# A change to a kernel

A Trainium2 kernel in Tile for eight cores. Each change is traced through the code before it is run; then its result is given, and at the end why.

## The inputs

From the reference program:

~~~python
D_MODEL = 1024
BATCH = 1
SEQ = 256
DEPTH = 2
N_META = 16
D_CONV = D_MODEL // 2
CONV_WIDTH = 3
D_ATTN = D_MODEL - D_CONV
ATTN_HEAD_DIM = 64
N_ATTN_HEADS = D_ATTN // (2 * ATTN_HEAD_DIM)
QK_W = N_ATTN_HEADS * 2 * ATTN_HEAD_DIM
V_W = N_ATTN_HEADS * 2 * ATTN_HEAD_DIM
D_IN = 3 * D_CONV + 2 * QK_W + V_W
ROPE_THETA = 10000.0
Q_BLOCK = 128
D_FF_DENSE = 2816
N_EXPERTS = 8
TOP_K = 2
D_FF_EXPERT = 3584
N_DENSE_LAYERS = (DEPTH + 1) // 2
N_MOE_LAYERS = DEPTH // 2
LN_EPS = 1e-5
RMS_EPS = 1e-5
DEEPNORM_ALPHA = (2 * DEPTH) ** 0.25
DEEPNORM_BETA = (8 * DEPTH) ** -0.25
kernel_name = 'hybrid_conv_diffattn_deepnorm_moe'
_drawn_inputs = setup_float32
def setup_float32(seed: int = 0) -> dict:
    key = jax.random.key(0)
    ks = jax.random.split(key, 26)
    f32 = jnp.float32
    def nrm(k, shape, s):
        return jax.random.normal(k, shape, f32) * s
    def gain(k, shape):
        return 1.0 + 0.01 * jax.random.normal(k, shape, f32)
    return {
        'x': nrm(ks[0], (BATCH, SEQ, D_MODEL), 1.0),
        'meta_tokens': nrm(ks[1], (N_META, D_MODEL), 1.0),
        'ln_emb_g': gain(ks[2], (D_MODEL,)),
        'ln_emb_b': nrm(ks[3], (D_MODEL,), 0.01),
        'w_in': nrm(ks[4], (DEPTH, D_MODEL, D_IN), D_MODEL ** -0.5),
        'conv_w': nrm(ks[5], (DEPTH, CONV_WIDTH, D_CONV), CONV_WIDTH ** -0.5),
        'lambda_q1': nrm(ks[6], (DEPTH, ATTN_HEAD_DIM), 0.1),
        'lambda_k1': nrm(ks[7], (DEPTH, ATTN_HEAD_DIM), 0.1),
        'lambda_q2': nrm(ks[8], (DEPTH, ATTN_HEAD_DIM), 0.1),
        'lambda_k2': nrm(ks[9], (DEPTH, ATTN_HEAD_DIM), 0.1),
        'subln_g': gain(ks[10], (DEPTH, 2 * ATTN_HEAD_DIM)),
        'w_out': nrm(ks[11], (DEPTH, D_MODEL, D_MODEL), D_MODEL ** -0.5 * DEEPNORM_BETA),
        'ln_mix_g': gain(ks[12], (DEPTH, D_MODEL)),
        'ln_mix_b': nrm(ks[13], (DEPTH, D_MODEL), 0.01),
        'ln_ffn_g': gain(ks[14], (DEPTH, D_MODEL)),
        'ln_ffn_b': nrm(ks[15], (DEPTH, D_MODEL), 0.01),
        'w_gate_dense': nrm(ks[16], (N_DENSE_LAYERS, D_MODEL, D_FF_DENSE), D_MODEL ** -0.5),
        'w_up_dense': nrm(ks[17], (N_DENSE_LAYERS, D_MODEL, D_FF_DENSE), D_MODEL ** -0.5),
        'w_down_dense': nrm(ks[18], (N_DENSE_LAYERS, D_FF_DENSE, D_MODEL), D_FF_DENSE ** -0.5 * DEEPNORM_BETA),
        'w_router': nrm(ks[19], (N_MOE_LAYERS, D_MODEL, N_EXPERTS), D_MODEL ** -0.5),
        'w_gate_moe': nrm(ks[20], (N_MOE_LAYERS, N_EXPERTS, D_MODEL, D_FF_EXPERT), D_MODEL ** -0.5),
        'w_up_moe': nrm(ks[21], (N_MOE_LAYERS, N_EXPERTS, D_MODEL, D_FF_EXPERT), D_MODEL ** -0.5),
        'w_down_moe': nrm(ks[22], (N_MOE_LAYERS, N_EXPERTS, D_FF_EXPERT, D_MODEL), D_FF_EXPERT ** -0.5 * DEEPNORM_BETA),
    }
def setup_float32(seed=0):
    import zlib
    import numpy as np
    out = dict(_drawn_inputs(seed))
    spreads = {}
    factors = {'ln_emb_g': 2.888,
     'lambda_q2': 4.388,
     'subln_g': 46.884,
     'ln_mix_g': 2.835,
     'ln_mix_b': 2.772,
     'ln_ffn_g': 2.853,
     'ln_ffn_b': 2.758}
    for name, (base, spread) in spreads.items():
        noise = np.random.default_rng([zlib.crc32(name.encode()), seed]).standard_normal(out[name].shape)
        drawn = base * np.exp(spread * noise) if base else spread * noise
        out[name] = __import__('jax').numpy.asarray(drawn.astype(out[name].dtype))
    for name, factor in factors.items():
        out[name] = (out[name] * factor).astype(out[name].dtype)
    return out
def setup_inputs():
    return {k: jnp.asarray(v).astype(jnp.bfloat16) for k, v in setup_float32(0).items()}
~~~

## The kernel

This version passes the check below.

~~~python
import math
import ml_dtypes
import numpy as np
from concourse import bass, mybir
F32 = mybir.dt.float32
BF = mybir.dt.bfloat16
HF = mybir.dt.float16
I32 = mybir.dt.int32
ALU = mybir.AluOpType
ACTF = mybir.ActivationFunctionType
AX = mybir.AxisListType
NM = 16
T = 272
D = 1024
KT = 8
FF = 352
FE = 3584
NFT = 28
EPS = 1e-5
ALPHA = 4.0 ** 0.25
GROUPS = [list(range(8))]
ALLC = ("core_a", "core_b", "hbm")
def input_shard_spec():
    return {
        "x": (None, ALLC, None),
        "meta_tokens": (ALLC, None),
        "conv_w": (None, None, ALLC),
        "w_out": (None, None, ALLC),
        "w_gate_dense": (None, None, ALLC),
        "w_up_dense": (None, None, ALLC),
        "w_down_dense": (None, ALLC, None),
        "w_gate_moe": (None, ALLC, None, None),
        "w_up_moe": (None, ALLC, None, None),
        "w_down_moe": (None, ALLC, None, None),
    }
def _tables():
    inv = 1.0 / (10000.0 ** (np.arange(0, 64, 2, dtype=np.float64) / 64))
    pos = np.arange(T, dtype=np.float64)
    ang = np.concatenate([inv, inv])[:, None] * pos[None, :]
    cos = np.tile(np.cos(ang), (2, 1))
    sin = np.tile(np.sin(ang), (2, 1))
    iota = np.tile(np.arange(256, dtype=np.float64)[None, :], (128, 1))
    half = []
    for h in range(2):
        qpos = np.concatenate([8 * h + np.arange(8), 16 + 128 * h + np.arange(128)])
        msk = np.where(np.arange(T)[None, :] <= (16 + 128 * h + np.arange(128))[:, None], 0.0, -1e30)
        mm = np.zeros((128, 16))
        mm[:8] = np.where(np.arange(16)[None, :] <= (8 * h + np.arange(8))[:, None], 0.0, -1e30)
        half.append(np.concatenate([cos[:, qpos] * 0.125, sin[:, qpos] * 0.125, msk, mm], axis=1))
    hconst = np.stack(half).astype(np.float32)
    ident = np.eye(128)
    perm = np.zeros((128, 128))
    for m in range(128):
        if m % 64 < 32:
            perm[m + 32, m] = -1.0
        else:
            perm[m - 32, m] = 1.0
    upper = np.triu(np.ones((128, 128)), 1)
    ones = np.ones((128, 128))
    bconst = ident.astype(ml_dtypes.bfloat16)
    sconst = np.concatenate([ident, upper, ones, ones / 1024.0], axis=1).astype(np.float16)
    fconst = np.concatenate([cos, sin, iota, ident, perm, ones / 128.0], axis=1).astype(np.float32)
    return fconst, hconst, bconst, sconst
def kernel(tc, ins, outs):
    nc = tc.nc
    V, S, P, G, SP = nc.vector, nc.scalar, nc.tensor, nc.gpsimd, nc.sync
    out = outs[0]
    pid = nc.sync.partition_id()
    pidv = nc.vector.partition_id()
    halfv = pidv % 2
    halfs = pid % 2
    grp = pid // 2
    fconst, hconst, bconst, sconst = _tables()
    fdr = nc.inline_tensor(fconst, name="tab_f")
    hdr = nc.inline_tensor(hconst, name="tab_h")
    bdr = nc.inline_tensor(bconst, name="tab_b")
    sdr = nc.inline_tensor(sconst, name="tab_s")
    import contextlib
    es = contextlib.ExitStack()
    cp = es.enter_context(tc.sbuf_pool(name="consts", bufs=1))
    ap = es.enter_context(tc.sbuf_pool(name="acts", bufs=1))
    mp_ = es.enter_context(tc.sbuf_pool(name="wmoe", bufs=1))
    es1 = contextlib.ExitStack()
    wp = es1.enter_context(tc.sbuf_pool(name="weights", bufs=1))
    fp1 = es1.enter_context(tc.sbuf_pool(name="phase1", bufs=1))
    pp = es.enter_context(tc.psum_pool(name="ps", bufs=1))
    def ps(shape, dtype=F32, tag="b"):
        bufs = {"b": 8}[tag]
        return pp.tile(shape, dtype, tag=tag, bufs=bufs, name="ps_" + tag)
    xt = fp1.tile([34, D], BF, tag="sm", name="xt")
    SP.dma_start(out=xt[0:2, :], in_=ins["meta_tokens"][:, :])
    SP.dma_start(out=xt[2:34, :], in_=ins["x"][0])
    identb = cp.tile([128, 128], BF, name="identb")
    S.dma_start(out=identb[:], in_=bdr[:, :])
    hcs = cp.tile([128, 4, 128], HF, name="hcs")
    S.dma_start(out=hcs[:], in_=sdr[:].rearrange("p (a b) -> p a b", a=4))
    ident, upper, ones, o1024 = (hcs[:, i, :] for i in range(4))
    vr = cp.tile([96, 128], BF, name="vr")
    V.memset(vr[:], 0.0)
    S.dma_start(out=vr[0:8, :], in_=ins["ln_emb_g"].rearrange("(k p) -> k p", p=128))
    S.dma_start(out=vr[8:16, :], in_=ins["ln_emb_b"].rearrange("(k p) -> k p", p=128))
    for i, n in enumerate(["ln_mix_g", "ln_mix_b", "ln_ffn_g", "ln_ffn_b"]):
        S.dma_start(out=vr[16 + 16 * i:32 + 16 * i, :], in_=ins[n].rearrange("l (k p) -> (l k) p", p=128))
    S.dma_start(out=vr[80:82, :], in_=ins["subln_g"][:, :])
    S.dma_start(out=vr[82:88, 0:64], in_=ins["conv_w"].rearrange("l k c -> (l k) c"))
    epst = cp.tile([128, 1], F32, name="epst")
    V.memset(epst[:], EPS)
    lamr = fp1.tile([128, 4, 128], BF, tag="f272", bufs=5, name="lamr")
    for i, n in enumerate(["lambda_q1", "lambda_k1", "lambda_q2", "lambda_k2"]):
        S.dma_start(out=lamr[:, i, :], in_=ins[n].rearrange("l d -> (l d)").unsqueeze(0).broadcast_to([128, 128]))
    hc = cp.tile([128, 560], F32, name="hc")
    fc = cp.tile([128, 1184], F32, name="fc")
    wrt = cp.tile([128, KT, 8], BF, name="wrt")
    wr32 = cp.tile([128, KT, 8], F32, name="wr32")
    w_in = ins["w_in"]
    def load_win(l):
        src = w_in[l].rearrange("(k p) e -> p k e", p=128)
        t = wp.tile([128, KT, 576], BF, tag="win", name=f"win{l}")
        SP.dma_start(out=t[:, :, 0:128], in_=src[:, :, bass.ds(grp * 128 + 2048, 128)])
        SP.dma_start(out=t[:, :, 128:256], in_=src[:, :, bass.ds(grp * 128 + 1536, 128)])
        SP.dma_start(out=t[:, :, 256:384], in_=src[:, :, bass.ds(grp * 128 + 2560, 128)])
        SP.dma_start(out=t[:, :, 384:448], in_=src[:, :, bass.ds(pid * 64 + 512, 64)])
        SP.dma_start(out=t[:, :, 448:512], in_=src[:, :, bass.ds(pid * 64 + 1024, 64)])
        SP.dma_start(out=t[:, :, 512:576], in_=src[:, :, bass.ds(pid * 64, 64)])
        return t
    def load_wout(l):
        wc = wp.tile([64, 8, 128], BF, tag="woutc", name=f"woutc{l}")
        wa = wp.tile([128, 4, 128], BF, tag="wouta", name=f"wouta{l}")
        SP.dma_start(out=wc[:], in_=ins["w_out"][l, 0:512, :].rearrange("(j p) c -> p j c", p=64))
        SP.dma_start(out=wa[:], in_=ins["w_out"][l, 512:1024, :].rearrange("(j p) c -> p j c", p=128))
        return wc, wa
    SP.dma_start(out=hc[:], in_=hdr[bass.ds(halfs, 1)].rearrange("a p f -> (a p) f"))
    SP.dma_start(out=fc[:], in_=fdr[:, :])
    win0 = load_win(0)
    wout0 = load_wout(0)
    SP.dma_start(out=wrt[:], in_=ins["w_router"][0].rearrange("(k p) e -> p k e", p=128))
    cosk, sink, iota, identf, perm, o128 = fc[:, 0:272], fc[:, 272:544], fc[:, 544:800], fc[:, 800:928], fc[:, 928:1056], fc[:, 1056:1184]
    cosq, sinq, msk, mskm = hc[:, 0:136], hc[:, 136:272], hc[:, 272:544], hc[:, 544:560]
    ffp = wp
    wgd = ffp.tile([128, KT, FF], BF, name="wgd")
    wud = ffp.tile([128, KT, FF], BF, name="wud")
    wdd = ffp.tile([128, 3, D], BF, name="wdd")
    SP.dma_start(out=wgd[:], in_=ins["w_gate_dense"][0].rearrange("(k p) f -> p k f", p=128))
    SP.dma_start(out=wud[:], in_=ins["w_up_dense"][0].rearrange("(k p) f -> p k f", p=128))
    SP.dma_start(out=wdd[:, 0:2, :], in_=ins["w_down_dense"][0, 0:256, :].rearrange("(k p) f -> p k f", p=128))
    SP.dma_start(out=wdd[0:96, 2, :], in_=ins["w_down_dense"][0, 256:352, :])
    vps = ps([128, 88], BF)
    P.transpose(vps[:], vr[0:88, :], identb[0:88, 0:88])
    vec = cp.tile([128, 88], F32, name="vec")
    V.tensor_copy(vec[:], vps[:])
    def gb(i, l):
        return vec[:, 16 + 32 * i + 8 * l:24 + 32 * i + 8 * l], vec[:, 32 + 32 * i + 8 * l:40 + 32 * i + 8 * l]
    lsc = fp1.tile([128, 128], F32, tag="f272", bufs=5, name="lsc")
    lsum = cp.tile([128, 4], F32, name="lsum")
    for j in range(2):
        V.tensor_tensor(lsc[:], lamr[:, 2 * j, :], lamr[:, 2 * j + 1, :], ALU.mult)
        V.tensor_reduce(lsum[:, 2 * j:2 * j + 2], lsc[:].rearrange("p (l d) -> p l d", l=2), AX.X, ALU.add)
    lex = cp.tile([128, 4], F32, name="lex")
    S.activation(lex[:], lsum[:], ACTF.Exp)
    nlam = cp.tile([128, 2], F32, name="nlam")
    V.tensor_tensor(nlam[:], lex[:, 2:4], lex[:, 0:2], ALU.subtract)
    linit = [0.8 - 0.6 * math.exp(-0.3 * l) for l in range(2)]
    for l in range(2):
        V.tensor_scalar(nlam[:, l:l + 1], nlam[:, l:l + 1], -linit[l], None, ALU.add)
    sg = cp.tile([128, 2], F32, name="sg")
    for l in range(2):
        V.tensor_scalar(sg[:, l:l + 1], vec[:, 80 + l:81 + l], 1.0 - linit[l], None, ALU.mult)
    def exchange(shared, parts, **kw):
        with tc.collective(replica_groups=GROUPS, shared_outs=[t[:] for t in shared], sems=1) as cc:
            (r,) = cc.sems
            inc = 0
            for o, i, k in parts:
                inc += cc.remote_dma_broadcast_einops(o, i, remote_sem=r, **k)
            cc.wait_inc(r, inc, acquire=[t[:] for t in shared])
    def gather_hT(hbs, l):
        pat = dict(repeat="R p k t -> S p k (R t)")
        hTs, parts = [], []
        for i, hb in enumerate(hbs):
            hT = fp1.tile([128, KT, T], HF, tag=f"hT{i}", name=f"hT{i}_{l}")
            parts += [(hT[:, :, 16:272], hb[:, :, 2:34], pat), (hT[:, :, 0:16], hb[:, :, 0:2], pat)]
            hTs.append(hT)
        exchange(hTs, parts)
        return hTs
    def layer_norm(s, n, g, b, nm, terms=1, dt=HF):
        st = ap.tile([128, KT, 2, 34], HF, tag="st", name="st" + nm)
        V.tensor_scalar(st[:, :, 0, 0:n], s, 0.0625, None, ALU.mult)
        S.activation(st[:, :, 1, 0:n], s, ACTF.Square, scale=0.0625)
        mp = ps([128, 2, n])
        for k in range(KT):
            P.matmul(mp[:], o1024, st[:, k, :, 0:n], start=k == 0, stop=k == KT - 1)
        m2 = ap.tile([128, 3, 34], F32, tag="m2", name="m2" + nm)
        V.tensor_copy(m2[:, 2, 0:n], mp[:, 0, :])
        V.tensor_tensor(m2[:, 0, 0:n], m2[:, 2, 0:n], m2[:, 2, 0:n], ALU.mult)
        V.tensor_tensor(m2[:, 0, 0:n], mp[:, 1, :], m2[:, 0, 0:n], ALU.subtract)
        S.activation(m2[:, 1, 0:n], m2[:, 0, 0:n], ACTF.Ln, bias=epst[:], scale=256.0)
        S.activation(m2[:, 1, 0:n], m2[:, 1, 0:n], ACTF.Exp, scale=-0.5)
        h = ap.tile([128, KT, 34], F32, tag="h", bufs=2, name="h" + nm)
        t1 = ap.tile([128, KT, 34], F32, tag="t1", name="t1" + nm)
        hb = ap.tile([128, KT, 34], dt, tag="hb", name="hb" + nm)
        bcm = m2[:, 2, 0:n].unsqueeze(1).broadcast_to([128, KT, n])
        bcr = m2[:, 1, 0:n].unsqueeze(1).broadcast_to([128, KT, n])
        V.scalar_tensor_tensor(t1[:, :, 0:n], bcm, -16.0, s, ALU.mult, ALU.add)
        V.tensor_tensor(t1[:, :, 0:n], t1[:, :, 0:n], bcr, ALU.mult)
        V.tensor_tensor(t1[:, :, 0:n], t1[:, :, 0:n], g.unsqueeze(2).broadcast_to([128, KT, n]), ALU.mult)
        V.tensor_tensor(hb[:, :, 0:n], t1[:, :, 0:n], b.unsqueeze(2).broadcast_to([128, KT, n]), ALU.add)
        G.tensor_tensor(h[:, :, 0:n], t1[:, :, 0:n], b.unsqueeze(2).broadcast_to([128, KT, n]), ALU.add)
        if terms == 1:
            return h, [hb]
        hl = ap.tile([128, KT, 34], dt, tag="hl", name="hl" + nm)
        V.tensor_tensor(t1[:, :, 0:n], t1[:, :, 0:n], b.unsqueeze(2).broadcast_to([128, KT, n]), ALU.add)
        V.tensor_tensor(hl[:, :, 0:n], t1[:, :, 0:n], hb[:, :, 0:n], ALU.subtract)
        return h, [hb, hl]
    xp = ps([128, KT, 34], BF)
    for k in range(KT):
        P.transpose(xp[:, k, :], xt[:, 128 * k:128 * k + 128], identb[0:34, 0:34])
    sx = ap.tile([128, KT, 34], F32, tag="s", name="sx")
    V.tensor_copy(sx[:], xp[:])
    h, hb = layer_norm(sx[:], 34, vec[:, 0:8], vec[:, 8:16], "e", terms=2)
    wgc = [mp_.tile([128, KT, 512], BF, offset=16384 * c, name=f"wgc{c}") for c in range(7)]
    wuc = [mp_.tile([128, KT, 512], BF, offset=16384 * c + 8192, name=f"wuc{c}") for c in range(7)]
    srcg = ins["w_gate_moe"][0, 0].rearrange("(k p) f -> p k f", p=128)
    srcu = ins["w_up_moe"][0, 0].rearrange("(k p) f -> p k f", p=128)
    srcd = ins["w_down_moe"][0, 0].rearrange("(k p) f -> p k f", p=128)
    def mixer(l, h, hb, win, wout):
        nq0 = 8 if l == 0 else 0
        hTs = gather_hT(hb, f"m{l}")
        hqs = []
        for i, hT in enumerate(hTs):
            hq = fp1.tile([128, KT, 136], HF, tag=f"hq{i}", name=f"hq{i}_{l}")
            if nq0:
                V.tensor_copy(hq[:, :, 0:8], hT[:, :, bass.ds(halfv * 8, 8)])
            V.tensor_copy(hq[:, :, 8:136], hT[:, :, bass.ds(halfv * 128 + 16, 128)])
            hqs.append(hq)
        def proj(out_, w0, w1, xs, lo=0):
            for k in range(KT):
                for i, x in enumerate(xs):
                    P.matmul(out_, win[:, k, w0:w1], x[:, k, lo:], start=k == 0 and i == 0, stop=k == KT - 1 and i == len(xs) - 1)
        kp = ps([128, T])
        proj(kp[:], 0, 128, hTs)
        q0 = 8 - nq0
        qp = ps([128, 136])
        proj(qp[:, q0:136], 128, 256, hqs, q0)
        kb = fp1.tile([128, T], F32, tag="kb", name=f"kb{l}")
        S.copy(kb[:], kp[:])
        qb = fp1.tile([128, 136], F32, tag="qb", name=f"qb{l}")
        S.copy(qb[:, q0:136], qp[:, q0:136])
        krp = ps([128, T])
        P.matmul(krp[:], perm, kb[:], start=True, stop=True)
        qrp = ps([128, 136])
        P.matmul(qrp[:, q0:136], perm, qb[:, q0:136], start=True, stop=True)
        kt1 = fp1.tile([128, T], F32, tag="f272", bufs=5, name=f"kt1{l}")
        kt2 = fp1.tile([128, T], F32, tag="f272", bufs=5, name=f"kt2{l}")
        kT = fp1.tile([128, T], F32, tag="kT", name=f"kT{l}")
        V.tensor_tensor(kt1[:], kp[:], cosk, ALU.mult)
        V.tensor_tensor(kt2[:], krp[:], sink, ALU.mult)
        V.tensor_tensor(kT[:], kt1[:], kt2[:], ALU.add)
        qt1 = fp1.tile([128, 136], F32, tag="qt1", name=f"qt1{l}")
        qt2 = fp1.tile([128, 136], F32, tag="qt2", name=f"qt2{l}")
        qT = fp1.tile([128, 136], F32, tag="qT", name=f"qT{l}")
        V.tensor_tensor(qt1[:, q0:], qp[:, q0:136], cosq[:, q0:], ALU.mult)
        V.tensor_tensor(qt2[:, q0:], qrp[:, q0:136], sinq[:, q0:], ALU.mult)
        V.tensor_tensor(qT[:, q0:], qt1[:, q0:], qt2[:, q0:], ALU.add)
        scs = []
        for c in range(2):
            sp_ = ps([128, T])
            P.matmul(sp_[:], qT[64 * c:64 * c + 64, 8:136], kT[64 * c:64 * c + 64, :], start=True, stop=True)
            scs.append(sp_)
        if nq0:
            smp = [ps([8, 16]) for _ in range(2)]
            for c in range(2):
                P.matmul(smp[c][:], qT[64 * c:64 * c + 64, 0:8], kT[64 * c:64 * c + 64, 0:16], start=True, stop=True)
        vb = fp1.tile([128, 3, 128], F32, tag="vb", name=f"vb{l}")
        ktl = [(0, 128), (128, 256), (256, 272)]
        for j, (a, b) in enumerate(ktl):
            vp = ps([128, 128])
            for k in range(KT):
                for i, x in enumerate(hTs):
                    P.matmul(vp[0:b - a, :], x[:, k, a:b], win[:, k, 256:384], start=k == 0 and i == 0, stop=k == KT - 1 and i == len(hTs) - 1)
            S.copy(vb[0:b - a, j, :], vp[0:b - a, :])
        sm = fp1.tile([128, 2, T], F32, tag="sm", name=f"sm{l}")
        mx = fp1.tile([128, 2], F32, tag="mx", name=f"mx{l}")
        nmx = fp1.tile([128, 2], F32, tag="nmx", name=f"nmx{l}")
        pr = sm
        den = fp1.tile([128, 2], F32, tag="den", name=f"den{l}")
        rc = fp1.tile([128, 2], F32, tag="rc", name=f"rc{l}")
        for c in range(2):
            V.tensor_tensor(sm[:, c, :], scs[c][:], msk, ALU.add)
            V.tensor_reduce(mx[:, c:c + 1], sm[:, c, :], AX.X, ALU.max)
            V.tensor_scalar(nmx[:, c:c + 1], mx[:, c:c + 1], -1.0, None, ALU.mult)
            S.activation(pr[:, c, :], sm[:, c, :], ACTF.Exp, bias=nmx[:, c:c + 1], accum_out=den[:, c:c + 1])
        V.reciprocal(rc[:], den[:])
        V.tensor_tensor(rc[:, 1:2], rc[:, 1:2], nlam[:, l:l + 1], ALU.mult)
        at = fp1.tile([128, T], F32, tag="f272", bufs=5, name=f"at{l}")
        ab = fp1.tile([128, T], F32, tag="ab", name=f"ab{l}")
        V.tensor_scalar(at[:], pr[:, 0, :], rc[:, 0:1], None, ALU.mult)
        V.scalar_tensor_tensor(ab[:], pr[:, 1, :], rc[:, 1:2], at[:], ALU.mult, ALU.add)
        aT = fp1.tile([128, 3, 136], F32, tag="aT", name=f"aT{l}")
        atp = ps([128, 3, 128], F32)
        for j, (a, b) in enumerate(ktl):
            P.transpose(atp[0:b - a, j, :], ab[:, a:b], identf)
        V.tensor_copy(aT[:, 0:2, 8:136], atp[:, 0:2, :])
        V.tensor_copy(aT[0:16, 2, 8:136], atp[0:16, 2, :])
        op = ps([128, 136])
        if nq0:
            smm = fp1.tile([8, 2, 16], F32, name="smm")
            mm8 = fp1.tile([8, 8], F32, name="mm8")
            for c in range(2):
                V.tensor_tensor(smm[:, c, :], smp[c][:], mskm[0:8, :], ALU.add)
            V.tensor_reduce(mm8[:, 0:2], smm[:], AX.X, ALU.max)
            V.tensor_tensor(smm[:], smm[:], mm8[:, 0:2].unsqueeze(2).broadcast_to([8, 2, 16]), ALU.subtract)
            S.activation(smm[:], smm[:], ACTF.Exp)
            V.tensor_reduce(mm8[:, 2:4], smm[:], AX.X, ALU.add)
            V.reciprocal(mm8[:, 4:6], mm8[:, 2:4])
            V.tensor_tensor(mm8[:, 5:6], mm8[:, 5:6], nlam[0:8, l:l + 1], ALU.mult)
            amt = fp1.tile([8, 16], F32, name="amt")
            amb = fp1.tile([8, 16], F32, name="amb")
            V.tensor_scalar(amt[:], smm[:, 0, :], mm8[:, 4:5], None, ALU.mult)
            V.scalar_tensor_tensor(amb[:], smm[:, 1, :], mm8[:, 5:6], amt[:], ALU.mult, ALU.add)
            amp = ps([16, 8], F32)
            P.transpose(amp[:], amb[:], identf[0:8, 0:8])
            V.tensor_copy(aT[0:16, 0, 0:8], amp[:])
            P.matmul(op[:, 0:8], vb[0:16, 0, :], aT[0:16, 0, 0:8], start=True, stop=True)
        for j, (a, b) in enumerate(ktl):
            P.matmul(op[:, 8:136], vb[0:b - a, j, :], aT[0:b - a, j, 8:136], start=j == 0, stop=j == 2)
        osq = fp1.tile([128, 136], F32, tag="osq", name=f"osq{l}")
        S.activation(osq[:, q0:], op[:, q0:136], ACTF.Square)
        rp = ps([128, 136])
        P.matmul(rp[:, q0:136], o128, osq[:, q0:], start=True, stop=True)
        rs = fp1.tile([128, 136], F32, tag="rs", name=f"rs{l}")
        S.activation(rs[:, q0:], rp[:, q0:136], ACTF.Ln, bias=epst[:])
        S.activation(rs[:, q0:], rs[:, q0:], ACTF.Exp, scale=-0.5)
        ma = fp1.tile([128, 2, 136], HF, tag="ma", name=f"ma{l}")
        V.scalar_tensor_tensor(rs[:, q0:], op[:, q0:136], sg[:, l:l + 1], rs[:, q0:], ALU.mult, ALU.mult)
        V.tensor_copy(ma[:, 0, q0:], rs[:, q0:])
        V.tensor_tensor(ma[:, 1, q0:], rs[:, q0:], ma[:, 0, q0:], ALU.subtract)
        chp = ps([128, T])
        proj(chp[:], 384, 512, hTs)
        bp = ps([64, T])
        proj(bp[:], 512, 576, hTs)
        hh = fp1.tile([64, T], F32, tag="f272", bufs=5, name=f"hh{l}")
        S.copy(hh[:], chp[64:128, :])
        cv = fp1.tile([64, 2 + T], F32, tag="cv", name=f"cv{l}")
        V.memset(cv[:, 0:2], 0.0)
        V.tensor_tensor(cv[:, 2:274], chp[0:64, :], hh[:], ALU.mult)
        n0 = 0 if l == 0 else 16
        cy = fp1.tile([64, T], F32, tag="f272", bufs=5, name=f"cy{l}")
        cm = fp1.tile([64, 2, T], HF, tag="cm", name=f"cm{l}")
        cw = [vec[0:64, 82 + 3 * l + j:83 + 3 * l + j] for j in range(3)]
        V.tensor_scalar(cy[:, n0:], cv[:, n0:272], cw[0], None, ALU.mult)
        V.scalar_tensor_tensor(cy[:, n0:], cv[:, n0 + 1:273], cw[1], cy[:, n0:], ALU.mult, ALU.add)
        V.scalar_tensor_tensor(cy[:, n0:], cv[:, n0 + 2:274], cw[2], cy[:, n0:], ALU.mult, ALU.add)
        V.tensor_tensor(cy[:, n0:], cy[:, n0:], bp[:, n0:], ALU.mult)
        V.tensor_copy(cm[:, 0, n0:], cy[:, n0:])
        V.tensor_tensor(cm[:, 1, n0:], cy[:, n0:], cm[:, 0, n0:], ALU.subtract)
        cT = [ap.tile([64, 8, T], HF, tag=t, name=f"cT{t}{l}") for t in ("part", "rv")]
        exchange(cT, [(cT[i][:, :, n0:272], cm[:, i, n0:], dict(repeat="R p t -> S p R t")) for i in range(2)])
        mT = fp1.tile([128, 8, 2, 136], HF, tag="mT", name=f"mT{l}")
        exchange([mT], [(mT[:, :, :, q0:136], ma[:, :, q0:], dict(repeat="R p h t -> S p R h t"))])
        wc, wa = wout
        nt = T - n0
        def outproj(dst, ca, cb, ma_, mb_):
            for j in range(8):
                for i in range(2):
                    P.matmul(dst, wc[:, j, :], cT[i][:, j, ca:cb], start=j == 0 and i == 0, stop=False)
            for g in range(4):
                for i in range(2):
                    P.matmul(dst, wa[:, g, :], mT[:, 2 * g:2 * g + 2, i, ma_:mb_], start=False, stop=g == 3 and i == 1)
        yp = ps([128, 256])
        outproj(yp[:], 16, 272, 8, 136)
        if nq0:
            ypm = ps([128, 16])
            outproj(ypm[:], 0, 16, 0, 8)
        ysb = fp1.tile([128, T], F32, tag="f272", bufs=5, name=f"ysb{l}")
        V.tensor_copy(ysb[:, 16:], yp[:])
        if nq0:
            S.copy(ysb[:, 0:16], ypm[:])
        pat = dict(rearrange="R p (S t) -> S p R t")
        n = 34 if l == 0 else 32
        yr = ap.tile([128, 8, 34], F32, tag="yr", name=f"yr{l}")
        parts = [(yr[:, :, 2:34], ysb[:, 16:272], pat)]
        if nq0:
            parts.append((yr[:, :, 0:2], ysb[:, 0:16], pat))
        exchange([yr], parts)
        s = ap.tile([128, KT, 34], F32, tag="s", name=f"smix{l}")
        o = 34 - n
        V.scalar_tensor_tensor(s[:, :, 0:n], h[:, :, o:34], ALPHA, yr[:, :, o:34], ALU.mult, ALU.add)
        gg, bb = gb(0, l)
        return layer_norm(s[:, :, 0:n], n, gg, bb, f"m{l}", terms=2 - l)
    h, hb = mixer(0, h, hb, win0, wout0)
    hTs = gather_hT(hb, "f")
    fts = [(0, 128), (128, 256), (256, 352)]
    av = fp1.tile([128, 3, 2, T], HF, name="av")
    def gproj(dst, w, a, b):
        for k in range(KT):
            for i, x in enumerate(hTs):
                P.matmul(dst, w[:, k, a:b], x[:, k, :], start=k == 0 and i == 0, stop=k == KT - 1 and i == 1)
    for i, (a, b) in enumerate(fts):
        m = b - a
        gp_, up_ = ps([128, T]), ps([128, T])
        gproj(gp_[0:m, :], wgd, a, b)
        gproj(up_[0:m, :], wud, a, b)
        th = fp1.tile([128, T], F32, tag="f272", bufs=5, name="th")
        S.activation(th[0:m], gp_[0:m, :], ACTF.Silu)
        V.tensor_tensor(th[0:m], th[0:m], up_[0:m, :], ALU.mult)
        S.copy(av[0:m, i, 0, :], th[0:m])
        V.tensor_tensor(av[0:m, i, 1, :], th[0:m], av[0:m, i, 0, :], ALU.subtract)
    parts_ = [fp1.tile([128, KT, T], HF, tag=f"hT{i}", name=f"part{i}") for i in range(2)]
    for m in range(KT):
        dp = ps([128, T])
        for i, (a, b) in enumerate(fts):
            for t in range(2):
                P.matmul(dp[:], wdd[0:b - a, i, 128 * m:128 * m + 128], av[0:b - a, i, t, :], start=i == 0 and t == 0, stop=i == 2 and t == 1)
        S.copy(parts_[0][:, m, :], dp[:])
        V.tensor_tensor(parts_[1][:, m, :], dp[:], parts_[0][:, m, :], ALU.subtract)
    rvs = [ap.tile([128, 8, KT, 34], HF, tag=t, name=f"rvf{t}") for t in ("part", "rv")]
    pat = dict(rearrange="R p k (S t) -> S p R k t")
    exchange(rvs, [x for i in range(2) for x in ((rvs[i][:, :, :, 2:34], parts_[i][:, :, 16:272], pat), (rvs[i][:, :, :, 0:2], parts_[i][:, :, 0:16], pat))])
    sp_ = ps([128, KT, 34])
    for i in range(2):
        for r in range(8):
            P.matmul(sp_[:], ident, rvs[i][:, r], start=r == 0 and i == 0, stop=r == 7 and i == 1)
    s = ap.tile([128, KT, 34], F32, tag="s", name="sffn")
    V.scalar_tensor_tensor(s[:], h[:], ALPHA, sp_[:], ALU.mult, ALU.add)
    gg, bb = gb(1, 0)
    h, hb = layer_norm(s[:], 34, gg, bb, "f0", terms=2)
    win1 = load_win(1)
    wout1 = load_wout(1)
    for c in range(7):
        SP.dma_start(out=wgc[c][:], in_=srcg[:, :, 512 * c:512 * c + 512])
        SP.dma_start(out=wuc[c][:], in_=srcu[:, :, 512 * c:512 * c + 512])
    h, hb = mixer(1, h, hb, win1, wout1)
    es1.close()
    ap2 = es.enter_context(tc.sbuf_pool(name="phase2", bufs=1, reuse_waits="tile"))
    V.tensor_copy(wr32[:], wrt[:])
    lp = ps([32, 8])
    for k in range(KT):
        P.matmul(lp[:], h[:, k, 0:32], wr32[:, k, :], start=k == 0, stop=k == KT - 1)
    lg = ap2.tile([32, 8], F32, name="lg")
    V.tensor_copy(lg[:], lp[:])
    m8 = ap2.tile([32, 8], F32, name="m8")
    V.max(m8[:], lg[:])
    nm1 = ap2.tile([32, 4], F32, name="nm1")
    V.tensor_scalar(nm1[:, 0:1], m8[:, 0:1], -1.0, None, ALU.mult)
    ex = ap2.tile([32, 8], F32, name="ex")
    S.activation(ex[:], lg[:], ACTF.Exp, bias=nm1[:, 0:1])
    S.activation(nm1[:, 1:2], m8[:, 1:2], ACTF.Exp, bias=nm1[:, 0:1])
    V.tensor_scalar(nm1[:, 2:3], nm1[:, 1:2], 1.0, None, ALU.add)
    V.reciprocal(nm1[:, 3:4], nm1[:, 2:3])
    gt = ap2.tile([32, 8], F32, name="gt")
    V.tensor_scalar(gt[:], lg[:], m8[:, 1:2], nm1[:, 3:4], ALU.is_ge, ALU.mult)
    V.tensor_tensor(gt[:], gt[:], ex[:], ALU.mult)
    gcol = ap2.tile([128, 2], F32, name="gcol")
    exchange([gcol], [(gcol[:], gt[:], dict(rearrange="R (h t) S -> S (R t) h", sizes={"h": 2}))])
    (hb,) = hb
    tp = ps([32, KT, 128], HF)
    for k in range(KT):
        P.transpose(tp[:, k, :], hb[:, k, 0:32], ident)
    tm = ap2.tile([32, KT * 128], HF, name="tm")
    S.copy(tm[:].rearrange("p (k f) -> p k f", k=KT), tp[:])
    htm = ap2.tile([128, 2, D], HF, name="htm")
    exchange([htm], [(htm[:], tm[:], dict(repeat="R (h t) d -> S (R t) h d", sizes={"h": 2}))])
    sel = ap2.tile([128, 2], F32, name="sel")
    selb = ap2.tile([128, 3], HF, name="selb")
    V.memset(selb[:], 0.0)
    V.tensor_scalar(sel[:], gcol[:], 0.0, None, ALU.is_gt)
    V.tensor_copy(selb[:, 1:3], sel[:])
    pps = ps([128, 2])
    P.matmul(pps[:], upper, selb[:, 1:3], start=True, stop=False)
    P.matmul(pps[:], ones, selb[:, 0:2], start=False, stop=True)
    pos = ap2.tile([128, 2], F32, name="pos")
    V.scalar_tensor_tensor(pos[:], pps[:], 1.0, sel[:], ALU.add, ALU.mult)
    V.tensor_scalar(pos[:], pos[:], -1.0, None, ALU.add)
    C = 256
    NB = 2
    oh = ap2.tile([128, 2, 256], HF, name="oh")
    gm = ap2.tile([128, 2, 256], HF, name="gm")
    for j in range(2):
        V.tensor_scalar(oh[:, j, :], iota, pos[:, j:j + 1], None, ALU.is_equal)
        V.tensor_scalar(gm[:, j, :], iota, pos[:, j:j + 1], gcol[:, j:j + 1], ALU.is_equal, ALU.mult)
    hg = ap2.tile([128, KT, 256], HF, name="hg")
    for k in range(KT):
        gp_ = ps([128, C])
        for j in range(2):
            P.matmul(gp_[:], htm[:, j, 128 * k:128 * k + 128], oh[:, j, 0:C], start=j == 0, stop=j == 1)
        if k % 2:
            S.copy(hg[:, k, 0:C], gp_[:])
        else:
            V.tensor_copy(hg[:, k, 0:C], gp_[:])
    gT = ap2.tile([128, NB, 8, 2, 16], HF, name="gT")
    for blk in range(NB):
        for j in range(2):
            gtp = ps([128, 128], HF)
            P.transpose(gtp[:], gm[:, j, 128 * blk:128 * blk + 128], ident)
            V.tensor_copy(gT[:, blk, :, j, :], gtp[:].rearrange("p (r t) -> p r t", r=8))
    aE = ap2.tile([128, NFT, 256], HF, tag="big", name="aE")
    for f in range(NFT):
        gp_, up_ = ps([128, C]), ps([128, C])
        for k in range(KT):
            P.matmul(gp_[:], wgc[f // 4][:, k, 128 * (f % 4):128 * (f % 4) + 128], hg[:, k, 0:C], start=k == 0, stop=k == KT - 1)
        for k in range(KT):
            P.matmul(up_[:], wuc[f // 4][:, k, 128 * (f % 4):128 * (f % 4) + 128], hg[:, k, 0:C], start=k == 0, stop=k == KT - 1)
        th = ap2.tile([128, T], F32, tag="th", bufs=2, name="th")
        S.activation(th[:, 0:C], gp_[:], ACTF.Silu)
        V.tensor_tensor(aE[:, f, 0:C], th[:, 0:C], up_[:], ALU.mult)
    yE = ap2.tile([128, KT, 256], HF, name="yE")
    for m in range(KT):
        if m % 2 == 0:
            q = m // 2
            wd = mp_.tile([128, NFT, 256], BF, offset=16384 * q, name=f"wd{q}")
            SP.dma_start(out=wd[:], in_=srcd[:, :, 128 * m:128 * m + 256])
        dp = ps([128, C])
        for f in range(NFT):
            P.matmul(dp[:], wd[:, f, 128 * (m % 2):128 * (m % 2) + 128], aE[:, f, 0:C], start=f == 0, stop=f == NFT - 1)
        if m % 2:
            S.copy(yE[:, m, 0:C], dp[:])
        else:
            V.tensor_copy(yE[:, m, 0:C], dp[:])
    yt = ap2.tile([128, NB, D], HF, name="yt")
    for blk in range(NB):
        ytp = ps([128, KT, 128], HF)
        for k in range(KT):
            P.transpose(ytp[:, k, :], yE[:, k, 128 * blk:128 * blk + 128], ident)
        V.tensor_copy(yt[:, blk, :].rearrange("p (k f) -> p k f", k=KT), ytp[:])
    part = ap.tile([128, KT, T], HF, tag="part", name="partm")
    for k in range(KT):
        fp = ps([128, 256])
        for blk in range(NB):
            P.matmul(fp[:], yt[:, blk, 128 * k:128 * k + 128], gT[:, blk].rearrange("p r h t -> p (r h t)"), start=blk == 0, stop=blk == NB - 1)
        if k % 2:
            S.copy(part[:, k, 0:256], fp[:])
        else:
            V.tensor_copy(part[:, k, 0:256], fp[:])
    rv = ap.tile([128, 8, KT, 34], HF, tag="rv", name="rvm")
    exchange([rv], [(rv[:, :, :, 0:32], part[:, :, 0:256], dict(rearrange="R p k (S t) -> S p R k t"))])
    sp_ = ps([128, KT, 32])
    for r in range(8):
        P.matmul(sp_[:], ident, rv[:, r, :, 0:32], start=r == 0, stop=r == 7)
    s = ap.tile([128, KT, 34], F32, tag="s", name="smoe")
    V.scalar_tensor_tensor(s[:, :, 0:32], h[:, :, 0:32], ALPHA, sp_[:], ALU.mult, ALU.add)
    gg, bb = gb(1, 1)
    h, hb = layer_norm(s[:, :, 0:32], 32, gg, bb, "f1", dt=BF)
    (hb,) = hb
    tp = ps([32, KT, 128], BF)
    for k in range(KT):
        P.transpose(tp[:, k, :], hb[:, k, 0:32], identb)
    to = ap2.tile([32, D], BF, name="to")
    S.copy(to[:].rearrange("p (k f) -> p k f", k=KT), tp[:])
    ob = ap2.tile([32, 8, D], BF, tag="big", name="ob")
    exchange([ob], [(ob[:], to[:], dict(repeat="R p d -> S p R d"))])
    SP.dma_start(out=out[0].rearrange("(r p) d -> p r d", r=8), in_=ob[:])
    es.close()
~~~

## The check

Each version is built for the chip and then run in the instruction-level simulator with its race detector on. The run must end, and the outputs must be finite and agree with the reference within bounds. A version can fail by a data race, a semaphore race, a deadlock, NaN or inf, wrong values, a read of memory that it has not written, or a refusal by the build. The simulator fills memory that was never written with NaN and refuses most reads of bytes that still belong to an earlier tile. Tile gives a tile its slot at its first write; tiles of one tag take their slots in the order in which the code first writes them, while other ready work may be reordered; a deadlock over slots is found when the kernel is built.

## Change 1, to the kernel above

~~~diff
--- before.py
+++ after.py
@@ -113,26 +113,29 @@
     wrt = cp.tile([128, KT, 8], BF, name="wrt")
     wr32 = cp.tile([128, KT, 8], F32, name="wr32")
     w_in = ins["w_in"]
-    def load_win(l):
+    def hold(dma, anchor):
+        if anchor is not None:
+            tc.add_manual_dep(dma.ins, anchor.ins.name, mybir.DependencyInfo(mybir.DependencyClass.Sync, mybir.DependencyReason.DATA), reason="load window")
+        return dma
+    def load_win(l, anchor=None):
         src = w_in[l].rearrange("(k p) e -> p k e", p=128)
         t = wp.tile([128, KT, 576], BF, tag="win", name=f"win{l}")
-        SP.dma_start(out=t[:, :, 0:128], in_=src[:, :, bass.ds(grp * 128 + 2048, 128)])
-        SP.dma_start(out=t[:, :, 128:256], in_=src[:, :, bass.ds(grp * 128 + 1536, 128)])
-        SP.dma_start(out=t[:, :, 256:384], in_=src[:, :, bass.ds(grp * 128 + 2560, 128)])
-        SP.dma_start(out=t[:, :, 384:448], in_=src[:, :, bass.ds(pid * 64 + 512, 64)])
-        SP.dma_start(out=t[:, :, 448:512], in_=src[:, :, bass.ds(pid * 64 + 1024, 64)])
-        SP.dma_start(out=t[:, :, 512:576], in_=src[:, :, bass.ds(pid * 64, 64)])
+        hold(SP.dma_start(out=t[:, :, 0:128], in_=src[:, :, bass.ds(grp * 128 + 2048, 128)]), anchor)
+        hold(SP.dma_start(out=t[:, :, 128:256], in_=src[:, :, bass.ds(grp * 128 + 1536, 128)]), anchor)
+        hold(SP.dma_start(out=t[:, :, 256:384], in_=src[:, :, bass.ds(grp * 128 + 2560, 128)]), anchor)
+        hold(SP.dma_start(out=t[:, :, 384:448], in_=src[:, :, bass.ds(pid * 64 + 512, 64)]), anchor)
+        hold(SP.dma_start(out=t[:, :, 448:512], in_=src[:, :, bass.ds(pid * 64 + 1024, 64)]), anchor)
+        hold(SP.dma_start(out=t[:, :, 512:576], in_=src[:, :, bass.ds(pid * 64, 64)]), anchor)
         return t
-    def load_wout(l):
+    def load_wout(l, anchor=None):
         wc = wp.tile([64, 8, 128], BF, tag="woutc", name=f"woutc{l}")
         wa = wp.tile([128, 4, 128], BF, tag="wouta", name=f"wouta{l}")
-        SP.dma_start(out=wc[:], in_=ins["w_out"][l, 0:512, :].rearrange("(j p) c -> p j c", p=64))
-        SP.dma_start(out=wa[:], in_=ins["w_out"][l, 512:1024, :].rearrange("(j p) c -> p j c", p=128))
+        hold(SP.dma_start(out=wc[:], in_=ins["w_out"][l, 0:512, :].rearrange("(j p) c -> p j c", p=64)), anchor)
+        hold(SP.dma_start(out=wa[:], in_=ins["w_out"][l, 512:1024, :].rearrange("(j p) c -> p j c", p=128)), anchor)
         return wc, wa
     SP.dma_start(out=hc[:], in_=hdr[bass.ds(halfs, 1)].rearrange("a p f -> (a p) f"))
     SP.dma_start(out=fc[:], in_=fdr[:, :])
     win0 = load_win(0)
-    wout0 = load_wout(0)
     SP.dma_start(out=wrt[:], in_=ins["w_router"][0].rearrange("(k p) e -> p k e", p=128))
     cosk, sink, iota, identf, perm, o128 = fc[:, 0:272], fc[:, 272:544], fc[:, 544:800], fc[:, 800:928], fc[:, 928:1056], fc[:, 1056:1184]
     cosq, sinq, msk, mskm = hc[:, 0:136], hc[:, 136:272], hc[:, 272:544], hc[:, 544:560]
@@ -140,10 +143,11 @@
     wgd = ffp.tile([128, KT, FF], BF, name="wgd")
     wud = ffp.tile([128, KT, FF], BF, name="wud")
     wdd = ffp.tile([128, 3, D], BF, name="wdd")
-    SP.dma_start(out=wgd[:], in_=ins["w_gate_dense"][0].rearrange("(k p) f -> p k f", p=128))
-    SP.dma_start(out=wud[:], in_=ins["w_up_dense"][0].rearrange("(k p) f -> p k f", p=128))
-    SP.dma_start(out=wdd[:, 0:2, :], in_=ins["w_down_dense"][0, 0:256, :].rearrange("(k p) f -> p k f", p=128))
-    SP.dma_start(out=wdd[0:96, 2, :], in_=ins["w_down_dense"][0, 256:352, :])
+    def load_ffn(anchor):
+        hold(SP.dma_start(out=wgd[:], in_=ins["w_gate_dense"][0].rearrange("(k p) f -> p k f", p=128)), anchor)
+        hold(SP.dma_start(out=wud[:], in_=ins["w_up_dense"][0].rearrange("(k p) f -> p k f", p=128)), anchor)
+        hold(SP.dma_start(out=wdd[:, 0:2, :], in_=ins["w_down_dense"][0, 0:256, :].rearrange("(k p) f -> p k f", p=128)), anchor)
+        hold(SP.dma_start(out=wdd[0:96, 2, :], in_=ins["w_down_dense"][0, 256:352, :]), anchor)
     vps = ps([128, 88], BF)
     P.transpose(vps[:], vr[0:88, :], identb[0:88, 0:88])
     vec = cp.tile([128, 88], F32, name="vec")
@@ -220,8 +224,14 @@
     wuc = [mp_.tile([128, KT, 512], BF, offset=16384 * c + 8192, name=f"wuc{c}") for c in range(7)]
     srcg = ins["w_gate_moe"][0, 0].rearrange("(k p) f -> p k f", p=128)
     srcu = ins["w_up_moe"][0, 0].rearrange("(k p) f -> p k f", p=128)
+    moe_chunks = [(w, c) for c in range(7) for w in range(2)]
+    def load_moe(n, anchor):
+        for w, c in moe_chunks[:n]:
+            dst, src = (wgc, srcg) if w == 0 else (wuc, srcu)
+            hold(SP.dma_start(out=dst[c][:], in_=src[:, :, 512 * c:512 * c + 512]), anchor)
+        del moe_chunks[:n]
     srcd = ins["w_down_moe"][0, 0].rearrange("(k p) f -> p k f", p=128)
-    def mixer(l, h, hb, win, wout):
+    def mixer(l, h, hb, win, wout, loads):
         nq0 = 8 if l == 0 else 0
         hTs = gather_hT(hb, f"m{l}")
         hqs = []
@@ -232,11 +242,17 @@
             V.tensor_copy(hq[:, :, 8:136], hT[:, :, bass.ds(halfv * 128 + 16, 128)])
             hqs.append(hq)
         def proj(out_, w0, w1, xs, lo=0):
+            first = None
             for k in range(KT):
                 for i, x in enumerate(xs):
-                    P.matmul(out_, win[:, k, w0:w1], x[:, k, lo:], start=k == 0 and i == 0, stop=k == KT - 1 and i == len(xs) - 1)
+                    mm = P.matmul(out_, win[:, k, w0:w1], x[:, k, lo:], start=k == 0 and i == 0, stop=k == KT - 1 and i == len(xs) - 1)
+                    first = first or mm
+            return first
         kp = ps([128, T])
-        proj(kp[:], 0, 128, hTs)
+        first = proj(kp[:], 0, 128, hTs)
+        if wout is None:
+            wout = load_wout(l, first)
+        loads(first)
         q0 = 8 - nq0
         qp = ps([128, 136])
         proj(qp[:, q0:136], 128, 256, hqs, q0)
@@ -386,18 +402,25 @@
         V.scalar_tensor_tensor(s[:, :, 0:n], h[:, :, o:34], ALPHA, yr[:, :, o:34], ALU.mult, ALU.add)
         gg, bb = gb(0, l)
         return layer_norm(s[:, :, 0:n], n, gg, bb, f"m{l}", terms=2 - l)
-    h, hb = mixer(0, h, hb, win0, wout0)
+    def loads0(a):
+        load_ffn(a)
+        load_moe(3, a)
+    h, hb = mixer(0, h, hb, win0, None, loads0)
     hTs = gather_hT(hb, "f")
     fts = [(0, 128), (128, 256), (256, 352)]
     av = fp1.tile([128, 3, 2, T], HF, name="av")
     def gproj(dst, w, a, b):
         for k in range(KT):
             for i, x in enumerate(hTs):
-                P.matmul(dst, w[:, k, a:b], x[:, k, :], start=k == 0 and i == 0, stop=k == KT - 1 and i == 1)
+                mm = P.matmul(dst, w[:, k, a:b], x[:, k, :], start=k == 0 and i == 0, stop=k == KT - 1 and i == 1)
+        return mm
     for i, (a, b) in enumerate(fts):
         m = b - a
         gp_, up_ = ps([128, T]), ps([128, T])
-        gproj(gp_[0:m, :], wgd, a, b)
+        mm = gproj(gp_[0:m, :], wgd, a, b)
+        if i == 0:
+            win1 = load_win(1, mm)
+            load_moe(4, mm)
         gproj(up_[0:m, :], wud, a, b)
         th = fp1.tile([128, T], F32, tag="f272", bufs=5, name="th")
         S.activation(th[0:m], gp_[0:m, :], ACTF.Silu)
@@ -423,12 +446,7 @@
     V.scalar_tensor_tensor(s[:], h[:], ALPHA, sp_[:], ALU.mult, ALU.add)
     gg, bb = gb(1, 0)
     h, hb = layer_norm(s[:], 34, gg, bb, "f0", terms=2)
-    win1 = load_win(1)
-    wout1 = load_wout(1)
-    for c in range(7):
-        SP.dma_start(out=wgc[c][:], in_=srcg[:, :, 512 * c:512 * c + 512])
-        SP.dma_start(out=wuc[c][:], in_=srcu[:, :, 512 * c:512 * c + 512])
-    h, hb = mixer(1, h, hb, win1, wout1)
+    h, hb = mixer(1, h, hb, win1, None, lambda a: load_moe(5, a))
     es1.close()
     ap2 = es.enter_context(tc.sbuf_pool(name="phase2", bufs=1, reuse_waits="tile"))
     V.tensor_copy(wr32[:], wrt[:])
@@ -459,6 +477,7 @@
     S.copy(tm[:].rearrange("p (k f) -> p k f", k=KT), tp[:])
     htm = ap2.tile([128, 2, D], HF, name="htm")
     exchange([htm], [(htm[:], tm[:], dict(repeat="R (h t) d -> S (R t) h d", sizes={"h": 2}))])
+    gather_inst = None
     sel = ap2.tile([128, 2], F32, name="sel")
     selb = ap2.tile([128, 3], HF, name="selb")
     V.memset(selb[:], 0.0)
@@ -470,66 +489,82 @@
     pos = ap2.tile([128, 2], F32, name="pos")
     V.scalar_tensor_tensor(pos[:], pps[:], 1.0, sel[:], ALU.add, ALU.mult)
     V.tensor_scalar(pos[:], pos[:], -1.0, None, ALU.add)
-    C = 256
-    NB = 2
+    tps = ps([128, 1])
+    P.matmul(tps[:], ones, selb[:, 1:2], start=True, stop=False)
+    P.matmul(tps[:], ones, selb[:, 2:3], start=False, stop=True)
+    cnt = ap2.tile([128, 1], I32, name="cnt")
+    V.tensor_copy(cnt[:], tps[:])
     oh = ap2.tile([128, 2, 256], HF, name="oh")
     gm = ap2.tile([128, 2, 256], HF, name="gm")
     for j in range(2):
         V.tensor_scalar(oh[:, j, :], iota, pos[:, j:j + 1], None, ALU.is_equal)
         V.tensor_scalar(gm[:, j, :], iota, pos[:, j:j + 1], gcol[:, j:j + 1], ALU.is_equal, ALU.mult)
     hg = ap2.tile([128, KT, 256], HF, name="hg")
-    for k in range(KT):
-        gp_ = ps([128, C])
-        for j in range(2):
-            P.matmul(gp_[:], htm[:, j, 128 * k:128 * k + 128], oh[:, j, 0:C], start=j == 0, stop=j == 1)
-        if k % 2:
-            S.copy(hg[:, k, 0:C], gp_[:])
+    gT = ap2.tile([128, 2, 8, 2, 16], HF, name="gT")
+    aE = ap2.tile([128, NFT, 256], HF, tag="big", name="aE")
+    yE = ap2.tile([128, KT, 256], HF, name="yE")
+    yt = ap2.tile([128, 2, D], HF, name="yt")
+    sig = ap2.tile([128, 2, 512], F32, name="sig")
+    part = ap.tile([128, KT, T], HF, tag="part", name="partm")
+    load_moe(len(moe_chunks), gather_inst)
+    def evac(i, o, x):
+        if i % 2:
+            S.copy(o, x)
         else:
-            V.tensor_copy(hg[:, k, 0:C], gp_[:])
-    gT = ap2.tile([128, NB, 8, 2, 16], HF, name="gT")
-    for blk in range(NB):
-        for j in range(2):
-            gtp = ps([128, 128], HF)
-            P.transpose(gtp[:], gm[:, j, 128 * blk:128 * blk + 128], ident)
-            V.tensor_copy(gT[:, blk, :, j, :], gtp[:].rearrange("p (r t) -> p r t", r=8))
-    aE = ap2.tile([128, NFT, 256], HF, tag="big", name="aE")
-    for f in range(NFT):
-        gp_, up_ = ps([128, C]), ps([128, C])
+            V.tensor_copy(o, x)
+    def expert(C):
+        nb = (C + 127) // 128
+        cw = min(C, 128)
+        per = 512 // C if C > 64 else 4
+        per = min(per, 4)
         for k in range(KT):
-            P.matmul(gp_[:], wgc[f // 4][:, k, 128 * (f % 4):128 * (f % 4) + 128], hg[:, k, 0:C], start=k == 0, stop=k == KT - 1)
-        for k in range(KT):
-            P.matmul(up_[:], wuc[f // 4][:, k, 128 * (f % 4):128 * (f % 4) + 128], hg[:, k, 0:C], start=k == 0, stop=k == KT - 1)
-        th = ap2.tile([128, T], F32, tag="th", bufs=2, name="th")
-        S.activation(th[:, 0:C], gp_[:], ACTF.Silu)
-        V.tensor_tensor(aE[:, f, 0:C], th[:, 0:C], up_[:], ALU.mult)
-    yE = ap2.tile([128, KT, 256], HF, name="yE")
-    for m in range(KT):
-        if m % 2 == 0:
-            q = m // 2
+            gp_ = ps([128, C])
+            for j in range(2):
+                P.matmul(gp_[:], htm[:, j, 128 * k:128 * k + 128], oh[:, j, 0:C], start=j == 0, stop=j == 1)
+            evac(k, hg[:, k, 0:C], gp_[:])
+        wds = []
+        for f0 in range(0, NFT, per):
+            gp_, up_ = ps([128, per, C]), ps([128, per, C])
+            for dst, wc_ in ((gp_, wgc), (up_, wuc)):
+                for f in range(f0, f0 + per):
+                    for k in range(KT):
+                        P.matmul(dst[:, f - f0, :], wc_[f // 4][:, k, 128 * (f % 4):128 * (f % 4) + 128], hg[:, k, 0:C], start=k == 0, stop=k == KT - 1)
+            sg_ = sig[:, (f0 // per) % 2, 0:per * C].rearrange("p (a c) -> p a c", a=per)
+            S.activation(sg_, gp_[:], ACTF.Silu)
+            V.tensor_tensor(aE[:, f0:f0 + per, 0:C], sg_, up_[:], ALU.mult)
+        for blk in range(nb):
+            for j in range(2):
+                gtp = ps([128, 128], HF)
+                P.transpose(gtp[0:cw, :], gm[:, j, 128 * blk:128 * blk + cw], ident)
+                V.tensor_copy(gT[0:cw, blk, :, j, :], gtp[0:cw, :].rearrange("p (r t) -> p r t", r=8))
+        for q in range(4):
             wd = mp_.tile([128, NFT, 256], BF, offset=16384 * q, name=f"wd{q}")
-            SP.dma_start(out=wd[:], in_=srcd[:, :, 128 * m:128 * m + 256])
-        dp = ps([128, C])
-        for f in range(NFT):
-            P.matmul(dp[:], wd[:, f, 128 * (m % 2):128 * (m % 2) + 128], aE[:, f, 0:C], start=f == 0, stop=f == NFT - 1)
-        if m % 2:
-            S.copy(yE[:, m, 0:C], dp[:])
-        else:
-            V.tensor_copy(yE[:, m, 0:C], dp[:])
-    yt = ap2.tile([128, NB, D], HF, name="yt")
-    for blk in range(NB):
-        ytp = ps([128, KT, 128], HF)
-        for k in range(KT):
-            P.transpose(ytp[:, k, :], yE[:, k, 128 * blk:128 * blk + 128], ident)
-        V.tensor_copy(yt[:, blk, :].rearrange("p (k f) -> p k f", k=KT), ytp[:])
-    part = ap.tile([128, KT, T], HF, tag="part", name="partm")
-    for k in range(KT):
-        fp = ps([128, 256])
-        for blk in range(NB):
-            P.matmul(fp[:], yt[:, blk, 128 * k:128 * k + 128], gT[:, blk].rearrange("p r h t -> p (r h t)"), start=blk == 0, stop=blk == NB - 1)
-        if k % 2:
-            S.copy(part[:, k, 0:256], fp[:])
-        else:
-            V.tensor_copy(part[:, k, 0:256], fp[:])
+            SP.dma_start(out=wd[:], in_=srcd[:, :, 256 * q:256 * q + 256])
+            wds.append(wd)
+        for m in range(KT):
+            dp = ps([128, C])
+            for f in range(NFT):
+                P.matmul(dp[:], wds[m // 2][:, f, 128 * (m % 2):128 * (m % 2) + 128], aE[:, f, 0:C], start=f == 0, stop=f == NFT - 1)
+            evac(m, yE[:, m, 0:C], dp[:])
+            ytp = ps([128, nb, 128], HF)
+            for blk in range(nb):
+                P.transpose(ytp[0:cw, blk, :], yE[:, m, 128 * blk:128 * blk + cw], ident)
+            evac(m + 1, yt[0:cw, 0:nb, 128 * m:128 * m + 128], ytp[0:cw])
+            fp = ps([128, 256])
+            for blk in range(nb):
+                P.matmul(fp[:], yt[0:cw, blk, 128 * m:128 * m + 128], gT[0:cw, blk].rearrange("p r h t -> p (r h t)"), start=blk == 0, stop=blk == nb - 1)
+            evac(m, part[:, m, 0:256], fp[:])
+    nv = nc.values_load(cnt[0:1, 0:1], min_val=0, max_val=256)
+    arms = [80, 96, 128, 256]
+    def branch(i):
+        if i == len(arms) - 1:
+            expert(arms[i])
+            return
+        with tc.If(nv <= arms[i], preferred_fallthrough_block=True) as cmp:
+            expert(arms[i])
+        with cmp.Else():
+            branch(i + 1)
+    branch(0)
     rv = ap.tile([128, 8, KT, 34], HF, tag="rv", name="rvm")
     exchange([rv], [(rv[:, :, :, 0:32], part[:, :, 0:256], dict(rearrange="R p k (S t) -> S p R k t"))])
     sp_ = ps([128, KT, 32])
~~~

### Trace

1. The hunks in order:
- `hold`, `load_win`, `load_wout`: a manual Sync edge from each SP DMA to an anchor matmul. The early `wout0` load goes.
- `load_ffn`: the loads of `wgd`, `wud`, `wdd` become a function.
- `load_moe`: 14 chunks of `wgc`/`wuc`, loaded in portions.
- `mixer`: `proj` returns its first matmul; `wout` and `loads` are issued after `kp`.
- Dense FFN: `gproj` returns its last matmul; `win1` and four chunks hang on it.
- Router: `tps` (one PSUM bank) and `cnt` (int32).
- Expert: four runtime arms, C = 80, 96, 128, 256. `sig` replaces `th`; `wd{q}` is created inside each arm.

2. Is every moved weight written before its first read? `wout` is None for both layers, so `load_wout(l, first)` runs before `outproj`. `loads0` calls `load_ffn(a)` inside mixer 0, ahead of the first `gproj`. `win1` is written in the dense loop at i == 0, ahead of `mixer(1, ...)`. Each write precedes its reader in trace order under the same tile name, so the tracked read-after-write edges apply.

3. Are all MoE chunks loaded? `moe_chunks` yields (0,0),(1,0),(0,1),... Portions are 3, 4 and 5, then `load_moe(len(moe_chunks), gather_inst)` takes 14 - 12 = 2, which are (0,6) and (1,6). `w, c` unpacks in the order built. `gather_inst` is None, so `hold` returns without an edge. The `del` comes after the loop. All 14 are covered.

4. Can an anchor close a cycle? The first `kp` matmul needs `win` and the gathered `hT`, and none of the DMAs held on it. The anchor for `win1` is a `gproj` matmul that needs `wgd`, whose own anchor lies in mixer 0. `win1` takes the single `win` slot after mixer 0's projections, all earlier in dataflow than that `gproj`. `woutc1` waits for mixer 0's `outproj`, earlier than mixer 1's `kp`. SP issues these after the loads they depend on. Every wait points backwards, so no cycle appears here.

5. Is the count right? `selb` is zeroed, then columns 1 and 2 take `sel`. `tps` sums both columns over 128 partitions, giving 0 to 256, exact in fp32. `tensor_copy` casts PSUM to int32 in SBUF on VectorE. `start=True` then `stop=True` is one group on one column. `min_val=0, max_val=256` matches. `nv <= 80` picks 80, and the final arm takes 256, so no selected position is cut off.

6. PSUM in the expert. C=80: `per = min(512 // 80, 4) = 4`, so 4*80*4 = 1280 bytes. C=96: 5 becomes 4, 1536 bytes. C=128: 4, 2048 bytes. C=256: 2, 2048 bytes. All fit one bank, and 28 divides by 4 and by 2. Do several groups in one bank damage each other? Group f completes all eight k before group f+1 sends `start`. The Trainium skill's page on PSUM says `first_mm` clears bits, not data, so finished columns stay. First trip f0=0 writes columns 0 to 3; the last, f0=24 at per=4 or 26 at per=2, ends at f=27.

7. Uninitialised rows. For C=80, `nb`=1 and `cw`=80. `gtp[0:80]`, `gT[0:80, 0]`, `ytp[0:80]` and `yt[0:80, 0]` are written, and the `fp` matmul contracts over exactly `0:cw`. `hg` and `aE` are read on `0:C` only. For C=256, `nb`=2 and `cw`=128, all rows written. `part[:, m, 0:256]` is filled for m = 0..7, and the exchange reads 0:256.

8. Operands. Transposes write HF into HF PSUM with even runs (128 elements). `evac` alternates ScalarE and VectorE, both allowed in PSUM. `sig[:, (f0 // per) % 2, 0:per * C]` is at most 512 columns, the declared size. Its reuse two trips later is a tracked write-after-read within one tile.

9. Space. `sig` takes 4096 bytes where `th` took 2*1088 = 2176, a growth of 1920 bytes. The wmoe pool stays 7*16384 = 114688 bytes. Growth is small.

10. Overlay in the arms. `wd{q}` holds 28*256*2 = 14336 bytes at `16384*q`, over `wgc[q]` and part of `wuc[q]`. Within one arm all gate and up matmuls are traced before the `wd` DMA, so write-after-read edges order them. Is there trouble across arms? Trace order is arm 80 reading `wgc`, writing `wd`, then the Else arm reading `wgc` again. At run time only one arm executes, so no chip read of `wgc` follows a `wd` write. If release of `wgc` waited for readers in every arm, the first arm's `wd` would wait on a later arm, a build deadlock. The lines that decide how explicit `offset=` tiles are released across If and Else are not printed, so this remains open.

11. Slots that outlive the arms: `hg`, `gT`, `aE`, `yE`, `yt`, `sig` and `part` are declared outside, and each arm writes them before reading. `ob` shares tag `big` with `aE` and is written after all arms. Cores may take different arms, but no exchange sits inside an arm, so collective counts match.

12. Weighing. No fault on the executed path follows from the printed lines. The riskiest access is the `wd` DMA over `wgc`/`wuc` inside an arm. The order of `for f0 in range(0, NFT, per)` before `for q in range(4)` closes it for the arm that runs; the cross-arm release is the remaining doubt and would show as a deadlock at build. The forecast is a pass, with moderate confidence.

Verdict before the run: it passes the check (chance of passing: 62 in 100).

### Result

The version deadlocked.

~~~text
concourse.bass_interp.DeadlockException: Deadlock detected!
Tile wd0_1756 (needed by I-1757, InstDMACopy from kernel.py::542) is waiting for a slot of tag 'offset=0 bytes=14336 bufs=1 align_bytes=32' of pool 'wmoe' (bufs=1); live tiles on the bytes of that tag's free slots: wgc0_216, wuc0_223.
Tile wd1_1758 (needed by I-1759, InstDMACopy from kernel.py::542) is waiting for a slot of tag 'offset=16384 bytes=14336 bufs=1 align_bytes=32' of pool 'wmoe' (bufs=1); live tiles on the bytes of that tag's free slots: wgc1_217, wuc1_224.
Tile wd2_1760 (needed by I-1761, InstDMACopy from kernel.py::542) is waiting for a slot of tag 'offset=32768 bytes=14336 bufs=1 align_bytes=32' of pool 'wmoe' (bufs=1); live tiles on the bytes of that tag's free slots: wgc2_218, wuc2_225.
Tile wd3_1762 (needed by I-1763, InstDMACopy from kernel.py::542) is waiting for a slot of tag 'offset=49152 bytes=14336 bufs=1 align_bytes=32' of pool 'wmoe' (bufs=1); live tiles on the bytes of that tag's free slots: wgc3_219, wuc3_226.
If tiles on the same bytes must be live at the same time, give one of them other bytes, for example with offset= or a larger ring window.
Core 0, ins I-1765, InstMatmult from kernel.py::547 deadlocked waiting for instruction I-1757, InstDMACopy from kernel.py::542 to complete in instruction I-1765
Core 0, ins I-1766, InstMatmult from kernel.py::547 deadlocked waiting for instruction I-1757, InstDMACopy from kernel.py::542 to complete in instruction I-1766
Core 0, ins I-1766, InstMatmult from kernel.py::547 deadlocked waiting for instruction I-1765, InstMatmult from kernel.py::547 to start in instruction I-1766
Core 0, ins I-1767, InstMatmult from kernel.py::547 deadlocked waiting for instruction I-1766, InstMatmult from kernel.py::547 to start in instruction I-1767
Core 0, ins I-1770, InstMatmult from kernel.py::547 deadlocked waiting for instruction I-1757, InstDMACopy from /
~~~

## Trying a fix

The message says that `wd0_1756` to `wd3_1762`, 14336 bytes each at offsets 0, 16384, 32768 and 49152, wait for slots still held by `wgc0` to `wgc3` and `wuc0` to `wuc3`. Step 10 left this open. `expert` is traced four times. The first arm, C=80, writes `wd` over weights that the Else arms at 96, 128 and 256 still read in trace order. Those tiles cannot be released before arms that come later, while the first arm cannot finish without `wd`. Putting the `wd` loads inside the arms set this off. As long as each `wd{q}` is a tile of its own on these bytes, the last weight reader of every arm must precede the first `wd` write. Seven chunks of 16384 bytes fill `wmoe`, and 57344 more bytes exceed the room left, so the arms are split instead. The message is cut at the end.

~~~diff
--- before.py
+++ after.py
@@ -523,5 +523,4 @@
                 P.matmul(gp_[:], htm[:, j, 128 * k:128 * k + 128], oh[:, j, 0:C], start=j == 0, stop=j == 1)
             evac(k, hg[:, k, 0:C], gp_[:])
-        wds = []
         for f0 in range(0, NFT, per):
             gp_, up_ = ps([128, per, C]), ps([128, per, C])
@@ -538,8 +537,7 @@
                 P.transpose(gtp[0:cw, :], gm[:, j, 128 * blk:128 * blk + cw], ident)
                 V.tensor_copy(gT[0:cw, blk, :, j, :], gtp[0:cw, :].rearrange("p (r t) -> p r t", r=8))
-        for q in range(4):
-            wd = mp_.tile([128, NFT, 256], BF, offset=16384 * q, name=f"wd{q}")
-            SP.dma_start(out=wd[:], in_=srcd[:, :, 256 * q:256 * q + 256])
-            wds.append(wd)
+    def down(C):
+        nb = (C + 127) // 128
+        cw = min(C, 128)
         for m in range(KT):
             dp = ps([128, C])
@@ -557,13 +555,19 @@
     nv = nc.values_load(cnt[0:1, 0:1], min_val=0, max_val=256)
     arms = [80, 96, 128, 256]
-    def branch(i):
+    def branch(i, body):
         if i == len(arms) - 1:
-            expert(arms[i])
+            body(arms[i])
             return
         with tc.If(nv <= arms[i], preferred_fallthrough_block=True) as cmp:
-            expert(arms[i])
+            body(arms[i])
         with cmp.Else():
-            branch(i + 1)
-    branch(0)
+            branch(i + 1, body)
+    branch(0, expert)
+    wds = []
+    for q in range(4):
+        wd = mp_.tile([128, NFT, 256], BF, offset=16384 * q, name=f"wd{q}")
+        SP.dma_start(out=wd[:], in_=srcd[:, :, 256 * q:256 * q + 256])
+        wds.append(wd)
+    branch(0, down)
     rv = ap.tile([128, 8, KT, 34], HF, tag="rv", name="rvm")
     exchange([rv], [(rv[:, :, :, 0:32], part[:, :, 0:256], dict(rearrange="R p k (S t) -> S p R k t"))])
~~~

All gate and up reads now lie in the first set of arms, and the four `wd` tiles are first written after its join, so their slots can be freed. Both sets test the same `nv`, so `down` reads the columns that `expert` wrote. No SBUF bytes are added. The risk is a second fault behind the deadlock, in tiles first written inside an arm or in keeping `nv` across two sets. A pass is likely. Chance of passing: 82 in 100.

The patched version passed the check.

The pass confirms that the `wd` slots were the fault; the patched version was not run on a chip. The patch cures the fault for the check: every reader of `wgc` and `wuc` now precedes the first `wd` write. The four arms and load portions stay. It gives up the chance to load `wd0` while an arm's later gate and up matmuls run, and it tests `nv` in a second cascade. No other place shows this slip.

## Why change 1 failed

A tile's release depends on all of its accessors, and Tile schedules an If block as one unit, so the first arm cannot be interleaved with the Else that follows. Before the change the kernel was straight-line code: one pass over `f` read all of `wgc` and `wuc` before the first `wd` was written, so every release could come in time.

On a chip. The build stops while the instructions are being ordered, so no program exists and nothing reaches a chip.

The trace in hindsight. Step 10 went wrong. It wrote the mechanism out, "If release of `wgc` waited for readers in every arm, the first arm's `wd` would wait on a later arm, a build deadlock", then set it aside as resting on lines "not printed". The rules of slots decide it: a release depends on all accessors, and an If block is scheduled as a discrete unit. The four calls of `expert`, each reading `wgc` and allocating `wd`, are in the diff. That only one arm executes is true and beside the point, since slots are given at build time.

Its first half also took write-after-read edges to give the order within an arm; between different tiles on the same bytes a release is needed instead. Step 12 repeated this as "closes it for the arm that runs".

Step 4 looked for cycles only among the anchors and the `win` and `woutc` slots, not among the slots of `wmoe`; what it says of those is borne out by the pass, which left those loads as the change had them. The counts of steps 3 and 9 and the byte counts of step 6 hold. Step 6's "First trip f0=0 writes columns 0 to 3" is true only of `per` = 4: at `per` = 2, the arm for C=256, that trip writes `f` = 0 and 1. Nothing in the failure turns on it.

To carry over. When straight-line code that overlays a new tile on an old tile's bytes is duplicated into If/Else arms, check whether the old tile is written before the If and used in any arm: its release then comes after the block that needs the slot. Close the arms that read the old tile before the first write of the new one, or, where there is room, give the new tile other bytes.
